# A change to a kernel

A Trainium2 kernel in Tile for eight cores. Each change is traced through the code before it is run; then its result is given, and at the end why.

## The inputs

From the reference program:

~~~python
D_MODEL = 2048
BATCH = 1
SEQ = 512
DEPTH = 1
HEAD_DIM = 128
CONV_WIDTH = D_MODEL // 2
CONV_GROUPS = CONV_WIDTH // HEAD_DIM
DIL_PAIRS = ((128, 1), (512, 4), (2048, 16))
N_DIL = len(DIL_PAIRS)
HEADS_PER_DIL = (D_MODEL // 2) // HEAD_DIM
N_PAT_HEADS = N_DIL * HEADS_PER_DIL
ATTN_OUT_WIDTH = HEADS_PER_DIL * HEAD_DIM
MIX_WIDTH = CONV_WIDTH + ATTN_OUT_WIDTH
QKV_WIDTH = N_PAT_HEADS * HEAD_DIM
PROJ_WIDTH = 3 * CONV_WIDTH + 3 * QKV_WIDTH
SPLITS = [CONV_WIDTH, 2 * CONV_WIDTH, 3 * CONV_WIDTH,
          3 * CONV_WIDTH + QKV_WIDTH, 3 * CONV_WIDTH + 2 * QKV_WIDTH]
D_FF = 256 * (-(-(8 * D_MODEL) // (3 * 256)))
N_BUCKETS = 32
MAX_DISTANCE = 2048
BLK = 128
LN_EPS = 1e-5
ALPHA = (2 * DEPTH) ** 0.25
BETA = (8 * DEPTH) ** -0.25
kernel_name = "hybrid_conv_dilated_attn_deepnorm_layer"
_drawn_inputs = setup_float32
def setup_float32(seed: int = 0) -> dict:
    key = jax.random.key(0)
    ks = jax.random.split(key, 13)
    f32 = jnp.float32
    col_scale = jnp.concatenate([
        jnp.full((CONV_WIDTH,), BETA, f32),
        jnp.ones((2 * CONV_WIDTH + 2 * QKV_WIDTH,), f32),
        jnp.full((QKV_WIDTH,), BETA, f32)])
    return {
        "x": jax.random.normal(ks[0], (BATCH, SEQ, D_MODEL), f32),
        "w_in": jax.random.normal(ks[1], (DEPTH, D_MODEL, PROJ_WIDTH), f32) * (D_MODEL ** -0.5) * col_scale,
        "conv_mix_w": jax.random.normal(ks[2], (DEPTH, 3, CONV_WIDTH), f32) * (3 ** -0.5),
        "w_out": jax.random.normal(ks[3], (DEPTH, MIX_WIDTH, D_MODEL), f32) * (MIX_WIDTH ** -0.5) * BETA,
        "ln1_g": 1.0 + 0.02 * jax.random.normal(ks[4], (DEPTH, D_MODEL), f32),
        "ln1_b": 0.02 * jax.random.normal(ks[5], (DEPTH, D_MODEL), f32),
        "w_up": jax.random.normal(ks[6], (DEPTH, D_MODEL, 2 * D_FF), f32) * (D_MODEL ** -0.5) * BETA,
        "ffn_conv_w": jax.random.normal(ks[7], (DEPTH, 3, 2 * D_FF), f32) * (3 ** -0.5),
        "ffn_conv_b": 0.02 * jax.random.normal(ks[8], (DEPTH, 2 * D_FF), f32),
        "w_down": jax.random.normal(ks[9], (DEPTH, D_FF, D_MODEL), f32) * (D_FF ** -0.5) * BETA,
        "ln2_g": 1.0 + 0.02 * jax.random.normal(ks[10], (DEPTH, D_MODEL), f32),
        "ln2_b": 0.02 * jax.random.normal(ks[11], (DEPTH, D_MODEL), f32),
        "rel_bias": 0.2 * jax.random.normal(ks[12], (N_BUCKETS, N_PAT_HEADS), f32),
    }
def setup_float32(seed=0):
    import zlib
    import numpy as np
    out = dict(_drawn_inputs(seed))
    spreads = {}
    factors = {'ln1_g': 7.775,
     'ln1_b': 7.433,
     'ffn_conv_b': 8.0,
     'ln2_g': 8.202,
     'ln2_b': 8.328,
     'rel_bias': 8.0}
    for name, (base, spread) in spreads.items():
        noise = np.random.default_rng([zlib.crc32(name.encode()), seed]).standard_normal(out[name].shape)
        drawn = base * np.exp(spread * noise) if base else spread * noise
        out[name] = __import__('jax').numpy.asarray(drawn.astype(out[name].dtype))
    for name, factor in factors.items():
        out[name] = (out[name] * factor).astype(out[name].dtype)
    return out
def setup_inputs():
    return {k: jnp.asarray(v).astype(jnp.bfloat16) for k, v in setup_float32(0).items()}
~~~

## The kernel

This version passes the check below. Lines that stand in the diff are not repeated here, as marked.

~~~python
import math
import ml_dtypes
import numpy as np
import concourse.bass as bass
from concourse import mybir
ALL = [list(range(8))]
BF = mybir.dt.bfloat16
F32 = mybir.dt.float32
ALU = mybir.AluOpType
ACT = mybir.ActivationFunctionType
AX = mybir.AxisListType
D = 2048
S = 512
HALF = 256
HD = 128
DILS = (1, 4, 16)
DFF = 5632
FC = DFF // 8
KT = D // 128
ALPHA = 2.0 ** 0.25
SCALE = HD ** -0.5
EPS = 1e-5
NEG = -1e30
def input_shard_spec():
    return {}
def _bucket(dist):
    n = np.maximum(dist, 1).astype(np.float32)
    large = 16 + (np.log(n / 16) / math.log(2048 / 16) * 16).astype(np.int32)
    large = np.minimum(large, 31)
    return np.where(dist < 16, dist, large).astype(np.int32)
def _onehot():
    m = np.zeros((33, 3, 640), np.float32)
    dist = 511 - np.arange(640)
    for g, dil in enumerate(DILS):
        ok = (dist >= 0) & (dist % dil == 0) & (dist // dil <= 128)
        b = _bucket(np.clip(dist, 0, None))
        for j in range(640):
            m[b[j] if ok[j] else 32, g, j] = 1.0
    return m.astype(ml_dtypes.bfloat16)
# ... lines 40 to 118 stand in the diff
                base = part * DFF
                nc.sync.dma_start(
                    cwr[11 * t + r0:11 * t + r0 + 5, :],
                    s_[bass.ds(pid * FC + base, 640)].rearrange("(i c) -> i c", c=128),
                )
                nc.sync.dma_start(
# ... lines 125 to 142 stand in the diff
                dst = xT[:, kk * 8:kk * 8 + 8, t * 128:(t + 1) * 128]
                if kk == 0:
# ... lines 145 to 190 stand in the diff
                nc.tensor.matmul(
# ... lines 192 to 217 stand in the diff
                spans.append((g, k0, off))
                off += 128 * (n + 1 - k0)
            W = off
            s_sb = T([128, 1280], F32, O_S, f"s_sb{n}")
            for g, k0, o in spans:
                w = 128 * (n + 1 - k0)
                ps = psum("s")
                nc.tensor.matmul(
                    ps[:, 0:w], qk[2 * g][:, n * 128:(n + 1) * 128], qk[2 * g + 1][:, k0 * 128:(n + 1) * 128],
                    start=True, stop=True,
                )
                nc.vector.tensor_tensor(s_sb[:, o:o + w], ps[:, 0:w], strips[:, g, 512 - w:512], ALU.add)
            st = sp.tile([128, 4], F32, tag="attst", bufs=2, name="attst")
            nc.vector.reduce_max(st[:, 0:1], s_sb[:, 0:W], axis=AX.X, negate=True)
            P = T([128, 1280], BF, O_S + 5120 + 2560 * (n % 2), f"P{n}")
# ... lines 233 to 248 stand in the diff
                    py[:], V[:, kb, g * 128:(g + 1) * 128], PT[:, i * 128:(i + 1) * 128],
                    start=i == 0, stop=i == len(blocks) - 1,
# ... lines 251 to 362 stand in the diff
            for tap in (1, 0):
                nc.vector.scalar_tensor_tensor(
# ... lines 365 to 400 stand in the diff
~~~

## The check

Each version is built for the chip and then run in the instruction-level simulator with its race detector on. The run must end, and the outputs must be finite and agree with the reference within bounds. A version can fail by a data race, a semaphore race, a deadlock, NaN or inf, wrong values, a read of memory that it has not written, or a refusal by the build. The simulator fills memory that was never written with NaN and refuses most reads of bytes that still belong to an earlier tile. Tile gives a tile its slot at its first write; tiles of one tag take their slots in the order in which the code first writes them, while other ready work may be reordered; a deadlock over slots is found when the kernel is built.

## Change 1, to the kernel above

~~~diff
--- before.py
+++ after.py
@@ -40,79 +40,92 @@
 def kernel(tc, ins, outs):
     nc = tc.nc
     out = outs[0]
+    x, w_in, w_up = ins["x"], ins["w_in"], ins["w_up"]
     pid = nc.sync.partition_id()
-    x = ins["x"]
-    w_in = ins["w_in"]
-    w_up = ins["w_up"]
+    ET = mybir.EngineType
+    SYNC = mybir.DependencyInfo(mybir.DependencyClass.Sync, mybir.DependencyReason.DATA)
+    def after(later, earlier):
+        tc.add_manual_dep(later.ins, earlier.ins.name, SYNC, reason="paces the weight loads")
+    bf16 = ml_dtypes.bfloat16
     onehot_d = nc.inline_tensor(_onehot(), name="onehot_c")
-    ident_d = nc.inline_tensor(np.eye(128).astype(ml_dtypes.bfloat16), name="ident_c")
-    flip_d = nc.inline_tensor(np.eye(128)[::-1].copy().astype(ml_dtypes.bfloat16), name="flip_c")
+    ident_d = nc.inline_tensor(np.eye(128).astype(bf16), name="ident_c")
+    flip_d = nc.inline_tensor(np.eye(128)[::-1].copy().astype(bf16), name="flip_c")
     p = np.arange(128)
-    blk = ((p[:, None] // 4) == (p[None, :] // 4)).astype(np.float32) / D
+    blk = ((p[:, None] // 8) == (p[None, :] // 8)).astype(np.float32) / D
     blk_d = nc.inline_tensor(blk, name="blk_c")
-    sel = np.zeros((16, 4, 128), np.float32)
+    sel = np.zeros((32, 4, 128), np.float32)
     for i in range(4):
-        for c in range(4):
-            sel[4 * i + c, i, c::4] = 1.0
-    sel_d = nc.inline_tensor(sel.astype(ml_dtypes.bfloat16), name="sel_c")
+        for c in range(8):
+            sel[8 * i + c, i, c::8] = 1.0
+    sel_d = nc.inline_tensor(sel.astype(bf16), name="sel_c")
     scr = nc.dram_tensor("bias_scr", [3, 640], BF)
+    O_WIN, O_XT, O_WUP, O_HT, O_R1, O_WOUT = 0, 49152, 65536, 110592, 126976, 143360
+    O_STRIP = O_WOUT + 8192
+    O_QK = O_STRIP + 3072
+    O_V = O_QK + 6144
+    O_CV = O_V + 3072
+    O_Y = O_CV + 5152
+    O_S = O_Y + 2048
+    O_PART = O_S + 5120 + 2 * 2560 + 2560
+    O_MISC = O_PART + 2 * 4096
+    O_FF = O_QK + 1024
+    O_UB = O_WOUT
+    MAIN = O_MISC
     with (
         tc.sbuf_pool(name="main", bufs=1) as mp,
         tc.sbuf_pool(name="small", bufs=1) as sp,
         tc.psum_pool(name="ps", bufs=1) as pp,
+        tc.manual_schedule(engines={ET.PE, ET.DVE, ET.Activation, ET.Pool, ET.SP}),
     ):
         def T(shape, dt, off, name):
             return mp.tile(shape, dt, name=name, offset=off)
         def psum(tag, shape=(128, 512), dt=F32):
             n = {"mm": 3, "s": 2, "pt": 1, "y": 1, "misc": 1}[tag]
             return pp.tile(list(shape), dt, tag=tag, bufs=n, name="ps_" + tag)
-        O_WIN, O_XT, O_WUP, O_HT, O_R1, O_WOUT = 0, 49152, 65536, 110592, 126976, 135168
-        O_STRIP, O_QK, O_V, O_CV, O_Y, O_S = 143360, 146432, 152576, 155648, 160800, 162848
-        O_PART, O_GB, O_XR, O_H1, O_Z = 175648, 179744, 183840, 185888, 187936
-        O_UB = O_WOUT
-        O_FF = 146496
-        xs = []
-        for t in range(4):
-            xt_ = T([128, D], BF, O_WUP + 4096 * t, f"xs{t}")
-            nc.sync.dma_start(xt_[:], x[0, t * 128:(t + 1) * 128, :])
-            xs.append(xt_)
-        ident = sp.tile([128, 128], BF, name="ident")
-        nc.scalar.dma_start(ident[:], ident_d[:, :])
-        flip = sp.tile([128, 128], BF, name="flip")
-        nc.scalar.dma_start(flip[:], flip_d[:, :])
         def wload(tile, base):
-            nc.sync.dma_start(
+            return nc.sync.dma_start(
                 tile,
                 w_in[0, :, bass.ds(pid * 128 + base, 128)].rearrange("(k p) c -> p k c", p=128),
             )
+        xs = [T([128, D], BF, O_WUP + 4096 * t, f"xs{t}") for t in range(4)]
         wq = [T([128, KT, 128], BF, O_WIN + 4096 * i, f"wq{i}") for i in range(6)]
         wv = T([128, 3, KT, 128], BF, O_WIN + 4096 * 6, "wv")
         wc = [T([128, KT, 128], BF, O_WIN + 4096 * (9 + i), f"wc{i}") for i in range(3)]
-        for g in range(3):
-            wload(wq[2 * g][:], 3072 + g * 1024)
-            wload(wq[2 * g + 1][:], 6144 + g * 1024)
+        ident = sp.tile([128, 128], BF, name="ident")
+        nc.scalar.dma_start(ident[:], ident_d[:, :])
+        def xload(t):
+            nc.sync.dma_start(xs[t][:], x[0, t * 128:(t + 1) * 128, :])
+        xload(0)
+        xload(1)
+        wload(wq[0][:], 3072)
+        xload(2)
+        xload(3)
         oh = T([33, 3, 640], BF, O_PART, "oh")
         nc.scalar.dma_start(oh[:], onehot_d[:, :, :])
+        flip = sp.tile([128, 128], BF, name="flip")
+        nc.scalar.dma_start(flip[:], flip_d[:, :])
+        wload(wq[1][:], 6144)
         tbl = sp.tile([33, 3], BF, name="tbl")
         nc.vector.memset(tbl[32:33, :], NEG)
         with nc.allow_non_contiguous_dma(reason="32 table entries"):
             for g in range(3):
                 nc.sync.dma_start(tbl[0:32, g:g + 1], ins["rel_bias"][:, bass.ds(pid + g * 8, 1)])
+        for g in (1, 2):
+            wload(wq[2 * g][:], 3072 + g * 1024)
+            wload(wq[2 * g + 1][:], 6144 + g * 1024)
         for g in range(3):
             wload(wv[:, g], 9216 + g * 1024)
         for i in range(3):
             wload(wc[i][:], 1024 * (0, 2, 1)[i])
-        wout = T([128, 2, D], BF, O_WOUT, "wout")
-        for i in range(2):
-            nc.sync.dma_start(wout[:, i, :], ins["w_out"][0, bass.ds(pid * 128 + 1024 * i, 128), :])
         blk_s = sp.tile([128, 128], F32, name="blk")
-        nc.scalar.dma_start(blk_s[:], blk_d[:, :])
-        sel_s = sp.tile([16, 4, 128], BF, name="sel")
-        nc.scalar.dma_start(sel_s[:], sel_d[:, :, :])
-        gbr = sp.tile([16, 512], BF, name="gbr")
+        nc.gpsimd.dma_start(blk_s[:], blk_d[:, :])
+        sel_s = sp.tile([32, 4, 128], BF, name="sel")
+        nc.gpsimd.dma_start(sel_s[:], sel_d[:, :, :])
+        gbr = sp.tile([32, 256], BF, name="gbr")
         for i, n in enumerate(("ln1_g", "ln1_b", "ln2_g", "ln2_b")):
-            nc.sync.dma_start(gbr[4 * i:4 * i + 4, :], ins[n][0, :].rearrange("(c f) -> c f", c=4))
+            nc.gpsimd.dma_start(gbr[8 * i:8 * i + 8, :], ins[n][0, :].rearrange("(c f) -> c f", c=8))
         cwr = sp.tile([47, 128], BF, name="cwr")
+        nc.sync.dma_start(cwr[44:47, :], ins["conv_mix_w"][0, :, bass.ds(pid * 128, 128)])
         srcs = [ins["ffn_conv_w"][0, t, :] for t in range(3)] + [ins["ffn_conv_b"][0, :]]
         for t, s_ in enumerate(srcs):
             for part, r0 in ((0, 0), (1, 6)):
@@ -125,18 +138,19 @@
                     cwr[11 * t + 5:11 * t + 6, 64 * part:64 * part + 64],
                     s_[bass.ds(pid * FC + base + 640, 64)].unsqueeze(0),
                 )
-        nc.sync.dma_start(cwr[44:47, :], ins["conv_mix_w"][0, :, bass.ds(pid * 128, 128)])
-        xres = [T([128, 512], BF, O_XR + 1024 * h, f"xres{h}") for h in range(2)]
-        for h in range(2):
-            for t in range(2):
-                nc.sync.dma_start(
-                    xres[h][64 * t:64 * t + 64, :],
-                    x[0, bass.ds(pid * 16 + h * HALF + t * 128, 16), :].rearrange("p (c f) -> (p c) f", c=4),
-                )
+        wout = T([128, 2, D], BF, O_WOUT, "wout")
+        for i in range(2):
+            nc.sync.dma_start(wout[:, i, :], ins["w_out"][0, bass.ds(pid * 128 + 1024 * i, 128), :])
+        xres = [sp.tile([128, 256], BF, name=f"xres{t}") for t in range(4)]
+        for t in range(4):
+            nc.sync.dma_start(
+                xres[t][:], x[0, bass.ds(pid * 16 + t * 128, 16), :].rearrange("p (c f) -> (p c) f", c=8)
+            )
         xT = T([128, KT, S], BF, O_XT, "xT")
-        for t in range(4):
+        qk = [T([128, S], BF, O_QK + 1024 * i, f"qk{i}") for i in range(6)]
+        def xpose(t):
             for kk in range(2):
-                pt = psum("mm", (128, 8, 128), BF)
+                pt = psum("s", (128, 8, 128), BF)
                 for j in range(8):
                     k = kk * 8 + j
                     nc.tensor.transpose(pt[:, j, :], xs[t][:, k * 128:(k + 1) * 128], ident[:])
@@ -145,46 +159,69 @@
                     nc.vector.tensor_copy(dst, pt[:])
                 else:
                     nc.scalar.copy(dst, pt[:])
-        bvec = sp.tile([1, 3, 640], BF, name="bvec")
+        def evict_qk(i, ps):
+            if i % 2 == 0:
+                nc.scalar.mul(qk[i][:], ps[:], SCALE)
+            else:
+                nc.vector.tensor_copy(qk[i][:], ps[:])
+        def proj_qk(i):
+            ps = psum("mm")
+            for k in range(KT):
+                nc.tensor.matmul(ps[:], wq[i][:, k, :], xT[:, k, :], start=k == 0, stop=k == KT - 1)
+            evict_qk(i, ps)
+        xpose(0)
+        xpose(1)
+        ps0 = psum("mm")
+        def proj_q0(t):
+            sl = slice(t * 128, (t + 1) * 128)
+            for k in range(KT):
+                nc.tensor.matmul(ps0[:, sl], wq[0][:, k, :], xT[:, k, sl], start=k == 0, stop=k == KT - 1)
+        proj_q0(0)
+        proj_q0(1)
+        xpose(2)
+        proj_q0(2)
+        xpose(3)
+        proj_q0(3)
+        evict_qk(0, ps0)
+        bvec = T([1, 3, 640], BF, O_PART + 3840, "bvec")
         for g in range(3):
             for hh in range(2):
-                ps = psum("misc", (1, 320))
+                ps = psum("s", (1, 320))
                 nc.tensor.matmul(ps[:], tbl[:, g:g + 1], oh[:, g, hh * 320:(hh + 1) * 320], start=True, stop=True)
                 nc.vector.tensor_copy(bvec[:, g, hh * 320:(hh + 1) * 320], ps[:])
-        nc.sync.dma_start(scr[:, :].unsqueeze(0), bvec[:])
+        nc.gpsimd.dma_start(scr[:, :].unsqueeze(0), bvec[:])
         strips = T([128, 3, 512], BF, O_STRIP, "strips")
         rows = T([128, 3, 512], BF, O_S, "rows")
-        nc.sync.dma_start(rows[:], bass.AP(scr, 0, [[1, 128], [640, 3], [1, 512]]))
+        nc.gpsimd.dma_start(rows[:], bass.AP(scr, 0, [[1, 128], [640, 3], [1, 512]]))
+        proj_qk(1)
+        proj_qk(2)
         for g in range(3):
-            ps = psum("misc")
+            ps = psum("s")
             nc.tensor.matmul(ps[:], flip[:], rows[:, g, :], start=True, stop=True)
             nc.vector.tensor_copy(strips[:, g, :], ps[:])
-        GB = T([128, 4, 512], BF, O_GB, "GB")
+        proj_qk(3)
+        GB = sp.tile([128, 4, 256], BF, name="GB")
         for i in range(4):
-            ps = psum("misc")
+            ps = psum("misc", (128, 256))
             nc.tensor.matmul(ps[:], sel_s[:, i, :], gbr[:], start=True, stop=True)
             nc.scalar.copy(GB[:, i, :], ps[:])
+        mhalf = sp.tile([128, 1], F32, name="mhalf")
+        nc.gpsimd.memset(mhalf[:], -0.5)
+        epsv = sp.tile([128, 2], F32, name="epsv")
+        nc.gpsimd.memset(epsv[:, 0:1], 0.0)
+        nc.gpsimd.memset(epsv[:, 1:2], EPS)
+        proj_qk(4)
+        proj_qk(5)
         cw = sp.tile([128, 47], F32, name="cw")
         ps = psum("misc", (128, 48), BF)
         nc.tensor.transpose(ps[:, 0:47], cwr[:], ident[0:47, 0:47])
         nc.vector.tensor_copy(cw[:], ps[:, 0:47])
-        mhalf = sp.tile([128, 1], F32, name="mhalf")
-        nc.gpsimd.memset(mhalf[:], -0.5)
-        qk = [T([128, S], BF, O_QK + 1024 * i, f"qk{i}") for i in range(6)]
         V = T([128, 4, 384], BF, O_V, "V")
         u_sb = T([128, S], BF, O_CV, "u_sb")
         tcv = T([128, S + 8], F32, O_CV + 1024, "tcv")
         ccv = T([128, S], F32, O_CV + 1024 + 2080, "ccv")
         yT = [T([128, S], BF, O_Y + 1024 * i, f"yT{i}") for i in range(2)]
-        nc.gpsimd.memset(tcv[:, 0:2], 0.0)
-        for i in range(6):
-            ps = psum("mm")
-            for k in range(KT):
-                nc.tensor.matmul(ps[:], wq[i][:, k, :], xT[:, k, :], start=k == 0, stop=k == KT - 1)
-            if i % 2 == 0:
-                nc.scalar.mul(qk[i][:], ps[:], SCALE)
-            else:
-                nc.vector.tensor_copy(qk[i][:], ps[:])
+        nc.vector.memset(tcv[:, 0:2], 0.0)
         def v_tile(t):
             ps = psum("mm")
             for k in range(KT):
@@ -192,26 +229,25 @@
                     ps[:, 0:384], xT[:, k, t * 128:(t + 1) * 128], wv[:, :, k, :], start=k == 0, stop=k == KT - 1
                 )
             nc.scalar.copy(V[:, t, :], ps[:, 0:384])
-        def conv_half(h):
+        def conv(i, h):
             lo, hi = h * HALF, (h + 1) * HALF
-            pss = []
-            for i in range(3):
-                ps = psum("mm")
-                for k in range(KT):
-                    nc.tensor.matmul(ps[:, 0:HALF], wc[i][:, k, :], xT[:, k, lo:hi], start=k == 0, stop=k == KT - 1)
-                if i == 0:
-                    nc.scalar.copy(u_sb[:, lo:hi], ps[:, 0:HALF])
-                elif i == 1:
-                    nc.vector.tensor_tensor(tcv[:, 2 + lo:2 + hi], u_sb[:, lo:hi], ps[:, 0:HALF], ALU.mult)
-                    c_ = ccv[:, lo:hi]
-                    nc.vector.tensor_scalar(c_, tcv[:, lo:hi], cw[:, 44:45], None, ALU.mult)
-                    for tap in (1, 2):
-                        nc.vector.scalar_tensor_tensor(
-                            c_, tcv[:, lo + tap:hi + tap], cw[:, 44 + tap:45 + tap], c_, ALU.mult, ALU.add
-                        )
-                else:
-                    nc.vector.tensor_tensor(yT[0][:, lo:hi], ccv[:, lo:hi], ps[:, 0:HALF], ALU.mult)
-        def attention(n):
+            ps = psum("mm")
+            for k in range(KT):
+                nc.tensor.matmul(ps[:, 0:HALF], wc[i][:, k, :], xT[:, k, lo:hi], start=k == 0, stop=k == KT - 1)
+            if i == 0:
+                nc.scalar.copy(u_sb[:, lo:hi], ps[:, 0:HALF])
+            elif i == 1:
+                nc.vector.tensor_tensor(tcv[:, 2 + lo:2 + hi], u_sb[:, lo:hi], ps[:, 0:HALF], ALU.mult)
+                c_ = ccv[:, lo:hi]
+                nc.vector.tensor_scalar(c_, tcv[:, lo:hi], cw[:, 44:45], None, ALU.mult)
+                for tap in (1, 2):
+                    nc.vector.scalar_tensor_tensor(
+                        c_, tcv[:, lo + tap:hi + tap], cw[:, 44 + tap:45 + tap], c_, ALU.mult, ALU.add
+                    )
+            else:
+                nc.vector.tensor_tensor(yT[0][:, lo:hi], ccv[:, lo:hi], ps[:, 0:HALF], ALU.mult)
+        att = {}
+        def scores(n):
             spans, off = [], 0
             for g in range(3):
                 k0 = max(0, n - 1) if g == 0 else 0
@@ -233,16 +269,21 @@
             nc.scalar.activation(P[:, 0:W], s_sb[:, 0:W], ACT.Exp, bias=st[:, 0:1], accum_out=st[:, 1:2])
             nc.vector.reciprocal(st[:, 2:3], st[:, 1:2])
             nc.vector.tensor_scalar(P[:, 0:W], P[:, 0:W], st[:, 2:3], None, ALU.mult)
+            att[n] = (P, [(g, k0 + j, o + 128 * j) for g, k0, o in spans for j in range(n + 1 - k0)])
+        def probsT(n):
+            P, blocks = att[n]
             PT = T([128, 1280], BF, O_S + 10240, f"PT{n}")
-            blocks = [(g, k0 + j, o + 128 * j) for g, k0, o in spans for j in range(n + 1 - k0)]
-            for b0 in range(0, len(blocks), 4):
-                nb = min(4, len(blocks) - b0)
-                pt = psum("pt", (128, 512), BF)
+            half = (len(blocks) + 1) // 2
+            for b0, nb, tag in ((0, half, "pt"), (half, len(blocks) - half, "misc")):
+                pt = psum(tag, (128, 1024), BF)
                 for j in range(nb):
                     o = blocks[b0 + j][2]
                     nc.tensor.transpose(pt[:, j * 128:(j + 1) * 128], P[:, o:o + 128], ident[:])
-                eng = nc.vector.tensor_copy if (b0 // 4) % 2 == 0 else nc.scalar.copy
+                eng = nc.vector.tensor_copy if b0 == 0 else nc.scalar.copy
                 eng(PT[:, b0 * 128:(b0 + nb) * 128], pt[:, 0:nb * 128])
+            att[n] = (PT, blocks)
+        def values(n):
+            PT, blocks = att[n]
             py = psum("y", (128, 128))
             for i, (g, kb, o) in enumerate(blocks):
                 nc.tensor.matmul(
@@ -251,112 +292,120 @@
                 )
             nc.scalar.copy(yT[1][:, n * 128:(n + 1) * 128], py[:])
         npart = [0]
-        def send_parts(cc, sem, recv, lhs, rhs, nk, h):
+        def send_tile(cc, sem, recv, lhs, rhs, nk, t, fine=False):
+            part = T([128, 8, 256], BF, O_PART + 4096 * (npart[0] % 2), f"part{npart[0]}")
+            npart[0] += 1
             inc = 0
-            for t in range(2):
-                tok = h * HALF + t * 128
-                for c in range(4):
-                    ps = psum("mm")
-                    for k in range(nk):
-                        nc.tensor.matmul(
-                            ps[:], lhs(k, tok), rhs(k, c), start=k == 0, stop=k == nk - 1
+            for c in range(4):
+                ps = psum("mm")
+                for k in range(nk):
+                    nc.tensor.matmul(
+                        ps[:], lhs(k)[:, t * 128:(t + 1) * 128], rhs(k, c), start=k == 0, stop=k == nk - 1
+                    )
+                dst = part[:, 2 * c:2 * c + 2, :].rearrange("p a b -> p (a b)")
+                if c % 2 == 0:
+                    nc.scalar.copy(dst, ps[:])
+                else:
+                    nc.vector.tensor_copy(dst, ps[:])
+                if fine:
+                    for e in (2 * c, 2 * c + 1):
+                        inc += cc.remote_dma_broadcast_einops(
+                            recv[e:128:8, :, :], part[:, e, :], remote_sem=sem, rearrange="R (S p) f -> S p R f"
                         )
-                    part = T([128, 512], BF, O_PART + 1024 * (npart[0] % 4), f"part{npart[0]}")
-                    npart[0] += 1
-                    if c % 2 == 0:
-                        nc.scalar.copy(part[:], ps[:])
-                    else:
-                        nc.vector.tensor_copy(part[:], ps[:])
-                    dst = recv[64 * t + c:64 * t + 64:4, :, :]
-                    inc += cc.remote_dma_broadcast_einops(
-                        dst, part[:], remote_sem=sem, rearrange="R (S p) f -> S p R f"
-                    )
+            if not fine:
+                inc = cc.remote_dma_broadcast_einops(
+                    recv[:], part[:], remote_sem=sem, rearrange="R (S p) c f -> S (p c) R f"
+                )
             cc.wait_inc(sem, inc, acquire=[recv[:]])
-        nst = [0]
-        def norm(recv, resid, gi, hname, off):
-            ps = psum("y")
-            for r in range(8):
-                nc.tensor.matmul(ps[:], ident[:], recv[:, r, :], start=r == 0, stop=r == 7)
-            z = T([128, 512], F32, O_Z, "z" + hname)
-            zz = T([128, 512], F32, O_Z + 2048, "zz" + hname)
-            st = sp.tile([128, 8], F32, tag="lnst", bufs=2, name="lnst")
-            nc.vector.scalar_tensor_tensor(z[:], resid[:], ALPHA, ps[:], ALU.mult, ALU.add, accum_out=st[:, 0:1])
-            nc.scalar.activation(zz[:], z[:], ACT.Square, accum_out=st[:, 1:2])
+        ln = {}
+        def norm_a(key, recv, resid, on_pe=False):
+            st = sp.tile([128, 8], F32, tag="lnst", bufs=4, name="lnst")
+            z = sp.tile([128, 256], F32, tag="z", bufs=4, name="z")
+            zz = sp.tile([128, 256], F32, tag="zz", bufs=2, name="zz")
+            if on_pe:
+                ps = psum("y", (128, 256))
+                for r in range(8):
+                    nc.tensor.matmul(ps[:], ident[:], recv[:, r, :], start=r == 0, stop=r == 7)
+                acc = ps[:]
+            else:
+                nc.vector.tensor_reduce(zz[:], recv[:].rearrange("p r f -> p f r"), AX.X, ALU.add)
+                acc = zz[:]
+            nc.vector.scalar_tensor_tensor(z[:], resid[:], ALPHA, acc, ALU.mult, ALU.add, accum_out=st[:, 0:1])
+            zq = sp.tile([128, 256], F32, tag="zq", bufs=2, name="zq")
+            nc.scalar.activation(zq[:], z[:], ACT.Square, accum_out=st[:, 1:2])
+            ln[key] = (z, st)
+        def norm_b(key, gi):
+            z, st = ln[key]
             pm = psum("misc", (128, 2))
             nc.tensor.matmul(pm[:], blk_s[:], st[:, 0:2], start=True, stop=True)
-            nc.vector.tensor_copy(st[:, 2:4], pm[:])
-            nc.vector.tensor_tensor(st[:, 4:5], st[:, 2:3], st[:, 2:3], ALU.mult)
-            nc.vector.scalar_tensor_tensor(st[:, 5:6], st[:, 3:4], EPS, st[:, 4:5], ALU.add, ALU.subtract)
+            nc.vector.tensor_tensor(st[:, 2:4], pm[:], epsv[:], ALU.add)
+            nc.vector.scalar_tensor_tensor(
+                st[:, 5:6], st[:, 2:3], st[:, 2:3], st[:, 3:4], ALU.mult, ALU.subtract, reverse1=True
+            )
             nc.gpsimd.tensor_tensor(st[:, 6:7], st[:, 5:6], mhalf[:], ALU.pow)
-            nc.vector.scalar_tensor_tensor(zz[:], z[:], st[:, 2:3], GB[:, gi, :], ALU.subtract, ALU.mult)
-            hh = T([128, 512], BF, off, hname)
-            nc.vector.scalar_tensor_tensor(hh[:], zz[:], st[:, 6:7], GB[:, gi + 1, :], ALU.mult, ALU.add)
-            return hh
-        h1 = []
+            nc.vector.scalar_tensor_tensor(z[:], z[:], st[:, 2:3], GB[:, gi, :], ALU.subtract, ALU.mult)
+            name = f"h{gi}_{key[1]}"
+            if gi:
+                hh = T([128, 256], BF, O_XT + 14336 + 512 * key[1], name)
+            else:
+                hh = sp.tile([128, 256], BF, name=name)
+            nc.vector.scalar_tensor_tensor(hh[:], z[:], st[:, 6:7], GB[:, gi + 1, :], ALU.mult, ALU.add)
+            ln[key] = hh
         hT = [T([128, 8, 512], BF, O_HT + 8192 * h, f"hT{h}") for h in range(2)]
-        def mix_half(h):
-            recv = T([128, 8, 512], BF, O_R1, f"recv1_{h}")
-            with tc.collective(replica_groups=ALL, shared_outs=[recv[:], hT[h][:]], sems=2) as cc:
-                send_parts(
-                    cc, cc.sems[0], recv,
-                    lambda k, tok: yT[k][:, tok:tok + 128],
-                    lambda k, c: wout[:, k, c * 512:(c + 1) * 512], 2, h,
-                )
-                hh = norm(recv, xres[h], 0, f"h1_{h}", O_H1 + 1024 * h)
-                h1.append(hh)
-                pt = psum("misc", (128, 4, 128), BF)
-                for j in range(4):
+        recv1 = [T([128, 8, 256], BF, O_R1 + 4096 * t, f"recv1_{t}") for t in range(4)]
+        def gather_h(cc, sem, h):
+            hs = sp.tile([128, 2, 8, 2, 16], BF, tag="hs", bufs=2, name="hs")
+            for t in range(2):
+                hh = ln["m", 2 * h + t]
+                pt = psum("misc", (128, 2, 128), BF)
+                for j in range(2):
                     nc.tensor.transpose(pt[:, j, :], hh[:, j * 128:(j + 1) * 128], ident[:])
-                hs = sp.tile([128, 4, 4, 32], BF, tag="hs", bufs=2, name="hs")
-                nc.vector.tensor_copy(hs[:], pt[:].rearrange("d j (tp c) -> d j c tp", c=4))
-                inc = cc.remote_dma_broadcast_einops(
-                    hT[h][:], hs[:].rearrange("d j c tp -> d (j c tp)"), remote_sem=cc.sems[1],
-                    repeat="R p f -> S p R f",
-                )
-                cc.wait_inc(cc.sems[1], inc, acquire=[hT[h][:]])
-        v_tile(0)
-        v_tile(1)
-        attention(0)
-        attention(1)
-        conv_half(0)
-        mix_half(0)
-        v_tile(2)
-        v_tile(3)
-        attention(2)
-        attention(3)
-        conv_half(1)
-        mix_half(1)
+                src = pt[:].rearrange("d j (p c) -> d j c p", c=8)
+                for j in range(2):
+                    if t == 0:
+                        nc.vector.tensor_copy(hs[:, j, :, t, :], src[:, j])
+                    else:
+                        nc.scalar.copy(hs[:, j, :, t, :], src[:, j])
+            inc = cc.remote_dma_broadcast_einops(
+                hT[h][:], hs[:].rearrange("d j c t p -> d (j c t p)"), remote_sem=sem, repeat="R p f -> S p R f"
+            )
+            cc.wait_inc(sem, inc, acquire=[hT[h][:]])
         wup = T([128, KT, 2 * FC], BF, O_WUP, "wup")
-        for (dst0, src0, n) in ((0, 0, 704), (768, DFF, 640), (704, DFF + 640, 64)):
-            for q in range(4):
-                nc.sync.dma_start(
+        wdn = T([128, 6, D], BF, O_WIN, "wdn")
+        actT = T([128, 6, S], BF, O_WIN + 24576 + 32768, "actT")
+        ub = T([128, 11, S + 2], BF, O_UB, "ub")
+        nff = [0]
+        loads = []
+        def paced(dma, gate=None):
+            if len(loads) >= 2:
+                after(dma, loads[-2])
+            if gate is not None:
+                after(dma, gate)
+            loads.append(dma)
+        def load_up(q, gate=None):
+            rows_ = slice(q * 512, (q + 1) * 512)
+            for (dst0, src0, n) in ((0, 0, 704), (768, DFF, 640), (704, DFF + 640, 64)):
+                paced(nc.sync.dma_start(
                     wup[:, 4 * q:4 * q + 4, dst0:dst0 + n],
-                    w_up[0, q * 512:(q + 1) * 512, bass.ds(pid * FC + src0, n)].rearrange("(k p) c -> p k c", p=128),
-                )
-        wdn = T([128, 6, D], BF, O_WIN, "wdn")
-        nc.gpsimd.memset(wdn[64:128, 5, :], 0.0)
-        for i in range(5):
-            nc.sync.dma_start(wdn[:, i, :], ins["w_down"][0, bass.ds(pid * FC + i * 128, 128), :])
-        nc.sync.dma_start(wdn[0:64, 5, :], ins["w_down"][0, bass.ds(pid * FC + 640, 64), :])
-        actT = T([128, 6, S], BF, O_XT, "actT")
-        nc.gpsimd.memset(actT[64:128, 5, :], 0.0)
-        ub = T([128, 11, S + 2], BF, O_UB, "ub")
-        nc.gpsimd.memset(ub[:, :, 0:2], 0.0)
-        nff = [0]
+                    w_up[0, rows_, bass.ds(pid * FC + src0, n)].rearrange("(k p) c -> p k c", p=128),
+                ), gate)
+        def load_down():
+            nc.gpsimd.memset(wdn[64:128, 5, :], 0.0)
+            for i in range(5):
+                paced(nc.sync.dma_start(wdn[:, i, :], ins["w_down"][0, bass.ds(pid * FC + i * 128, 128), :]))
+            paced(nc.sync.dma_start(wdn[0:64, 5, :], ins["w_down"][0, bass.ds(pid * FC + 640, 64), :]))
         def up_conv(i, h):
             lo, hi = h * HALF, (h + 1) * HALF
-            ps = psum("mm" if i % 2 else "s")
+            ps = psum(("mm", "s")[nff[0] % 2])
             po = ps[:, 0:HALF].rearrange("c (t r p) -> c t r p", t=2, r=8)
+            hv = hT[h][:].rearrange("d r (j c t p) -> d j c t r p", j=2, c=8, t=2)
             for kt in range(KT):
-                c, j = kt // 4, kt % 4
-                rhs = hT[h][:].rearrange("d r (j c t p) -> d j c t r p", j=4, c=4, t=2)[:, j, c]
                 nc.tensor.matmul(
-                    po, wup[:, kt, i * 128:(i + 1) * 128], rhs, start=kt == 0, stop=kt == KT - 1
+                    po, wup[:, kt, i * 128:(i + 1) * 128], hv[:, kt % 2, kt // 2], start=kt == 0, stop=kt == KT - 1
                 )
             nc.scalar.copy(ub[:, i, 2 + lo:2 + hi], ps[:, 0:HALF])
-            slot = nff[0] % 6
+            cv = T([128, HALF], F32, O_FF + 1024 * (nff[0] % 6), f"cv{nff[0]}")
             nff[0] += 1
-            cv = T([128, HALF], F32, O_FF + 1024 * slot, f"cv{nff[0]}")
             nc.vector.tensor_scalar(
                 cv[:], ub[:, i, 2 + lo:2 + hi], cw[:, 22 + i:23 + i], cw[:, 33 + i:34 + i], ALU.mult, ALU.add
             )
@@ -365,36 +414,101 @@
                     cv[:], ub[:, i, tap + lo:tap + hi], cw[:, 11 * tap + i:11 * tap + i + 1], cv[:], ALU.mult, ALU.add
                 )
             return cv
-        def ffn_half(h):
+        def up_pair(i, h):
             lo, hi = h * HALF, (h + 1) * HALF
-            for i in (5, 0, 1, 2, 3, 4):
-                ca = up_conv(i, h)
-                sg = sp.tile([128, HALF], BF, tag="sg", bufs=2, name="sg")
-                if i == 5:
-                    nc.scalar.activation(sg[0:64, :], ca[64:128, :], ACT.Silu)
-                    nc.vector.tensor_tensor(actT[0:64, 5, lo:hi], ca[0:64, :], sg[0:64, :], ALU.mult)
-                else:
-                    cg = up_conv(6 + i, h)
-                    nc.scalar.activation(sg[:], cg[:], ACT.Silu)
-                    nc.vector.tensor_tensor(actT[:, i, lo:hi], ca[:], sg[:], ALU.mult)
-            recv = T([128, 8, 512], BF, O_WIN + 24576, f"recv3_{h}")
-            fin = T([128, 8, 512], BF, O_WIN + 32768 + 8192 * h, f"fin{h}")
-            with tc.collective(replica_groups=ALL, shared_outs=[recv[:], fin[:]], sems=2) as cc:
-                send_parts(
-                    cc, cc.sems[0], recv,
-                    lambda k, tok: actT[:, k, tok:tok + 128],
-                    lambda k, c: wdn[:, k, c * 512:(c + 1) * 512], 6, h,
-                )
-                yy = norm(recv, h1[h], 2, f"y_{h}", O_FF + 8192 + 1024 * h)
-                inc = cc.remote_dma_broadcast_einops(
-                    fin[:], yy[:], remote_sem=cc.sems[1], repeat="R p f -> S p R f"
-                )
-                cc.wait_inc(cc.sems[1], inc, acquire=[fin[:]])
-            for t in range(2):
-                tok = h * HALF + t * 128
-                nc.sync.dma_start(
-                    out[0, tok:tok + 128, :].rearrange("(r p) (c f) -> (p c) r f", r=8, c=4),
-                    fin[64 * t:64 * t + 64, :, :],
-                )
-        ffn_half(0)
-        ffn_half(1)
+            ca = up_conv(i, h)
+            sg = sp.tile([128, HALF], BF, tag="sg", bufs=2, name="sg")
+            if i == 5:
+                nc.scalar.activation(sg[0:64, :], ca[64:128, :], ACT.Silu)
+                nc.vector.tensor_tensor(actT[0:64, 5, lo:hi], ca[0:64, :], sg[0:64, :], ALU.mult)
+            else:
+                cg = up_conv(6 + i, h)
+                nc.scalar.activation(sg[:], cg[:], ACT.Silu)
+                nc.vector.tensor_tensor(actT[:, i, lo:hi], ca[:], sg[:], ALU.mult)
+        def store(t, fin):
+            nc.sync.dma_start(
+                out[0, t * 128:(t + 1) * 128, :].rearrange("(r p) (c f) -> (p c) r f", r=8, c=8), fin[:]
+            )
+        mix = (lambda k: yT[k], lambda k, c: wout[:, k, c * 512:(c + 1) * 512], 2)
+        down = (lambda k: actT[:, k, :], lambda k, c: wdn[:, k, c * 512:(c + 1) * 512], 6)
+        scores(0)
+        scores(1)
+        v_tile(0)
+        v_tile(1)
+        conv(0, 0)
+        probsT(0)
+        conv(1, 0)
+        values(0)
+        probsT(1)
+        conv(2, 0)
+        values(1)
+        with tc.collective(
+            replica_groups=ALL, shared_outs=[r[:] for r in recv1] + [h[:] for h in hT], sems=6
+        ) as cc:
+            load_up(0)
+            send_tile(cc, cc.sems[0], recv1[0], *mix, 0)
+            send_tile(cc, cc.sems[1], recv1[1], *mix, 1)
+            for q in (1, 2, 3):
+                load_up(q, cc.last_trigger)
+            scores(2)
+            v_tile(2)
+            scores(3)
+            v_tile(3)
+            norm_a(("m", 0), recv1[0], xres[0])
+            conv(0, 1)
+            probsT(2)
+            norm_a(("m", 1), recv1[1], xres[1])
+            conv(1, 1)
+            norm_b(("m", 0), 0)
+            values(2)
+            probsT(3)
+            norm_b(("m", 1), 0)
+            conv(2, 1)
+            gather_h(cc, cc.sems[4], 0)
+            values(3)
+            send_tile(cc, cc.sems[2], recv1[2], *mix, 2)
+            send_tile(cc, cc.sems[3], recv1[3], *mix, 3)
+            load_down()
+            nc.gpsimd.memset(actT[64:128, 5, :], 0.0)
+            nc.vector.memset(ub[:, :, 0:2], 0.0)
+            up_pair(5, 0)
+            up_pair(0, 0)
+            norm_a(("m", 2), recv1[2], xres[2])
+            norm_a(("m", 3), recv1[3], xres[3])
+            up_pair(1, 0)
+            norm_b(("m", 2), 0)
+            norm_b(("m", 3), 0)
+            up_pair(2, 0)
+            gather_h(cc, cc.sems[5], 1)
+        recv3 = [T([128, 8, 256], BF, O_WIN + 24576 + 4096 * t, f"recv3_{t}") for t in range(4)]
+        fin = [T([128, 8, 256], BF, O_WIN + 40960 + 4096 * t, f"fin{t}") for t in range(4)]
+        def finish(cc, t):
+            norm_b(("f", t), 2)
+            inc = cc.remote_dma_broadcast_einops(
+                fin[t][:], ln["f", t][:], remote_sem=cc.sems[4 + t], repeat="R p f -> S p R f"
+            )
+            cc.wait_inc(cc.sems[4 + t], inc, acquire=[fin[t][:]])
+            store(t, fin[t])
+        with tc.collective(
+            replica_groups=ALL, shared_outs=[r[:] for r in recv3] + [f[:] for f in fin], sems=8
+        ) as cc:
+            up_pair(3, 0)
+            up_pair(4, 0)
+            send_tile(cc, cc.sems[0], recv3[0], *down, 0)
+            send_tile(cc, cc.sems[1], recv3[1], *down, 1)
+            up_pair(5, 1)
+            up_pair(0, 1)
+            norm_a(("f", 0), recv3[0], ln["m", 0])
+            norm_a(("f", 1), recv3[1], ln["m", 1])
+            up_pair(1, 1)
+            finish(cc, 0)
+            finish(cc, 1)
+            up_pair(2, 1)
+            up_pair(3, 1)
+            up_pair(4, 1)
+            send_tile(cc, cc.sems[2], recv3[2], *down, 2)
+            send_tile(cc, cc.sems[3], recv3[3], *down, 3, fine=True)
+            norm_a(("f", 2), recv3[2], ln["m", 2])
+            finish(cc, 2)
+            norm_a(("f", 3), recv3[3], ln["m", 3], on_pe=True)
+            finish(cc, 3)
~~~

### Trace

1. Hunks in order.
 - Constants: `blk` and `sel` go to groups of 8. The offsets move, and `tc.manual_schedule(...)` fixes the order on five engines.
 - Loads: reordered. `gbr` becomes [32,256] and there are four `xres` of [128,256].
 - Projection: `xpose` uses tag "s", `proj_q0` splits q0 by token tile, and `bvec` and `GB` move.
 - Attention: split into `scores`, `probsT`, `values`, with tags "pt" and "misc" for the transposes.
 - Exchange: `send_tile`, `norm_a`, `norm_b`, `gather_h` with recv tiles per 128 tokens.
 - FFN: paced weight loads, `up_pair`, and two collectives with 6 and 8 semaphores.

2. Space, in bytes per partition. WIN 0–49152, XT –65536, WUP 65536+16·1408·2 = 110592, HT –126976, R1 –143360, WOUT –151552, STRIP –154624, QK –160768, V –163840, CV –168992, Y –171040, S 171040+12800 = 183840, PART –192032.
 The small pool holds ident 256, flip 256, blk 512, sel 1024, gbr 512, cwr 256, xres 2048, GB 2048, z 4096, zz 2048, zq 2048, h0 2048, hs 2048 and sg 1024, which is 20224. Padded to 32 bytes, tbl, mhalf and epsv take 96, cw 192, attst 64 and lnst 128, which is 480. The sum is 192032+20704 = 212736. The Trainium skill gives about 208 KiB usable, 212992. It fits, with little to spare.

3. PSUM: 3+2+1+1+1 = 8 banks. The largest new tiles, [128,1024] BF and [128,8,128] BF, are 2048 bytes each, one bank.

4. Does `proj_q0` lose sums by four `start=k == 0` groups in one bank? Group 0 ends at k=15 before group 1 starts, on one in-order engine. The Trainium skill says the first matmul clears bits, not data, and columns 0–127 receive no later accumulation. `evict_qk(0, ps0)` reads all 512 columns after the fourth group. The values stand.

5. Overlays early on. `oh` is 3840 bytes at O_PART and `bvec` 3840 bytes at O_PART+3840, ending at 7680 of 8192. `part0` takes that place later, when the bias matmuls and the store to `scr` are past in code order. `rows` (3072 bytes at O_S) is read by the flip matmuls before `s_sb0` is written. `scr` is written and read by gpsimd DMAs with a tracked DRAM tensor between them, as tile dependencies, so queue order is not relied on.

6. Attention order. P0 and P2 share a place: `probsT(0)` precedes `scores(2)`. PT0 to PT3 share one: `probsT(1)` follows `values(0)`, `probsT(2)` follows `values(1)`, `probsT(3)` follows `values(2)`. For n=3 there are 2+4+4 = 10 blocks, half=5, so each PSUM tile uses 640 of 1024 columns. For n=0 there are 3 blocks, split 2 and 1.

7. Late overlays. `ub` is 11·514·2 = 11308 bytes from 143360, to 154668: it covers wout, strips and 44 bytes of qk0. Its first write, `nc.vector.memset(ub[:, :, 0:2], 0.0)`, follows `send_tile(...*mix, 3)` and `scores(3)`. The cv slots are 155648–161792, over qk1–5 and the start of V; `values(3)` is earlier. `actT` is 57344–63488, `h2_*` 63488–65536, `fin` 40960–57344, `recv3` 24576–40960: adjacent, none overlapping another. All lie over wv, wc and xT, last read in `conv(2, 1)`. `wup` covers only xs, whose transposes are over.

8. Could peers write `recv3` or `fin` before this core is done with wv or xT? Both are named in `shared_outs` of the second collective, opened after `conv(2, 1)` in code; the earlier kernel put `recv3` and `fin` over dead weights under the same mechanism. `recv1` and `hT` lie on ground nothing else uses.

9. Index maps of the exchange. In `send_tile`, part column c·512 fills e=2c and 2c+1, 256 wide. `"R (S p) c f -> S (p c) R f"` gives 16·8 = 128 destination partitions, so partition = 8·p+c. `xres` uses the same (p c) order with rows pid·16+t·128. The fine form, `recv[e:128:8, :, :]`, names the same partitions, 16 each for e=0..7, and `inc` sums the eight. Within one collective each receive has its own semaphore, so no wait can be met by the increments of another tile of that collective.

10. `gather_h`: hs is [d, j, c, t, p], 2·8·2·16 = 512 elements, matching hT's f=512. In `up_conv`, c=kt//2 and j=kt%2, so the model column is c·256+j·128+d = kt·128+d, the row of `wup[:, kt]`. The tokens come out t·128+r·16+p, 256 of them. The AP has partition plus three dims.

11. `norm_b`: `blk_s` averages eight partitions of one token over D. `epsv` adds 0 to the mean and EPS to the mean square. With `reverse1=True` the second step is st3−mean², positive through EPS, and then pow −0.5. `tensor_tensor` has one PSUM input, allowed. The `on_pe` variant also feeds one PSUM operand. `pow` on GpSimd touches only SBUF. The positional order in `tensor_reduce(..., AX.X, ALU.add)` and the spelling of `reverse1` are not confirmed by the Trainium skill; its fp32 output gives no low-precision refusal.

12. Deadlock under fixed order? Each engine follows code order, and every wait is on something earlier in code: "misc" goes `probsT(2)`, pm of tile 0, `probsT(3)`, pm of tile 1, `gather_h`, each with its reader before the next writer. `lnst` and `z` have 4 slots; tile f0 comes after all four m tiles have run `norm_b`. `after(dma, loads[-2])` and the gate `cc.last_trigger` point backwards. Every core triggers before it waits, in the same sequence. `add_manual_dep(later.ins, earlier.ins.name, ...)` reads as later depending on earlier; the reverse direction would be a cycle, and the printed lines do not decide that signature.

13. Unwritten bytes? `wup` columns 0–704, 704–768 and 768–1408 are covered. `wdn` and `actT` chunk 5 have rows 64–127 zeroed. `tcv` and `ub` heads are zeroed before their first taps. `tbl` row 32 is set. `pid` comes from SP and is used only in `nc.sync` DMAs; the gpsimd loads are static.

14. Weighing: no fault is established. The riskiest access is remote writing of `fin` over xT, closed by the `shared_outs` list after `conv(2, 1)`. The remaining doubt is in builder items: the small SBUF margin, and argument forms. The forecast is that the version passes; failing that, refusal by the build is likeliest.

Verdict before the run: it passes the check (chance of passing: 73 in 100).

### Result

The version passed the check.

## Why change 1 passed

A near version deadlocked:

~~~text
concourse.bass_interp.DeadlockException: Deadlock detected!
Tile ps_misc_867 (needed by I-868, InstMatmult from kernel.py::340) is waiting for a slot of tag 'misc' of pool 'ps' (bufs=1); all of that tag's slots are held by ps_misc_860.
Tile PT3_852 (needed by I-866, InstTensorCopy from kernel.py::283) is waiting for a slot of tag 'offset=181280 bytes=2560 bufs=1 align_bytes=32' of pool 'main' (bufs=1); all of that tag's slots are held by PT2_803.
If the tiles on a line above must be live at the same time, raise bufs= for their tag or give some of them another tag.
[cut]
~~~

From that version to this one:

~~~diff
--- before.py
+++ after.py
@@ -69,5 +69,5 @@
     O_PART = O_S + 5120 + 2 * 2560 + 2560
     O_MISC = O_PART + 2 * 4096
-    O_FF = O_QK
+    O_FF = O_QK + 1024
     O_UB = O_WOUT
     MAIN = O_MISC
@@ -439,7 +439,7 @@
         probsT(0)
         conv(1, 0)
+        values(0)
         probsT(1)
         conv(2, 0)
-        values(0)
         values(1)
         with tc.collective(
@@ -461,9 +461,9 @@
             conv(1, 1)
             norm_b(("m", 0), 0)
+            values(2)
             probsT(3)
             norm_b(("m", 1), 0)
             conv(2, 1)
             gather_h(cc, cc.sems[4], 0)
-            values(2)
             values(3)
             send_tile(cc, cc.sems[2], recv1[2], *mix, 2)
~~~

The order of attention pieces under `tc.manual_schedule(...)` could most easily have broken. `PT2` and `PT3` share offset `O_S + 10240` = 181280, the offset in the near version's message. `probsT(3)` writes its second half into the single "misc" bank, and `norm_b(("m", 1), 0)` needs that bank for `pm`.

The near version put `values(2)` after `gather_h`. PE then stopped at I-868, the `blk_s` matmul of that `norm_b` (line 340, counted from the hunk headers), wanting the slot held by ps_misc_860, the bank of `probsT(3)`: its number lies between those of `PT3_852` and of I-866, a copy of line 283 that writes `PT3`. The copy that empties it writes `PT3`, which waited for `PT2`. Only `values(2)` releases `PT2`, and it stood behind I-868 on the same engine.

Here `values(2)` stands before `probsT(3)`. `PT2` is read out, both copies into `PT3` run, "misc" is freed, and `pm` follows. The other two differences are not in the message. The near version also had `probsT(1)` before `values(0)`, but PE got past that pair, since nothing between them on PE waited for the copies into `PT1`. Its `O_FF = O_QK` would have laid cv slot 0 over the last 44 bytes of `ub`, which the message does not reach. The rule comes from the message and the code: a slot is freed only when its readers have run, and in a fixed engine order those readers must not stand, on their own engine, behind an instruction that waits for that slot, directly or through another slot.

The trace in hindsight. Step 6 decided it, with `probsT(3)` following `values(2)`; step 12 added the "misc" order with each reader before the next writer. The two were not joined into the cycle that the near version met. The result settles, for the builder and simulator, the doubts left open: the small SBUF margin of steps 2 and 14, the forms of `tensor_reduce` and `reverse1` in step 11, and the direction of `add_manual_dep` in step 12, which the trace left as unconfirmed. Behaviour on a chip is not run.

To carry over. When a kernel with a fixed engine order splits a stage and interleaves it, check for each single-slot tile that the reader freeing it comes before the next writer, and before any same-engine instruction that waits on a bank which that writer's copy must empty.
